# A change to a kernel

A Trainium2 kernel in raw Bass. Each change is traced through the code before it is run; then its result is given, and at the end why.

## The inputs

From the reference program:

~~~python
D_MODEL = 1024
BATCH = 1
SEQ = 1024
DEPTH = 1
DEC_BATCH = 8
DEC_SEQ = 8
PAST_LEN = 1024
PAGE_SIZE = 128
ATTN_GROUPS = ((128, 1), (512, 4), (2048, 16))
N_ATTN_GROUPS = len(ATTN_GROUPS)
HEADS_PER_GROUP = 8
HEAD_DIM = 64
A_WIDTH = HEADS_PER_GROUP * HEAD_DIM
ATTN_SCALE = HEAD_DIM ** -0.5
SSD_EXPAND = 2
D_INNER = SSD_EXPAND * D_MODEL
SSD_HEAD_DIM = 64
SSD_HEADS = D_INNER // SSD_HEAD_DIM
SSD_GROUPS = 4
SSD_HEADS_PER_GROUP = SSD_HEADS // SSD_GROUPS
SSD_STATE = 128
CONV_W = 4
CONV_DIM = D_INNER + 2 * SSD_GROUPS * SSD_STATE
SSD_CHUNK = 128
D_FF = ((8 * D_MODEL + 3 * 256 - 1) // (3 * 256)) * 256
N_IN = 3 * N_ATTN_GROUPS * A_WIDTH + D_INNER + CONV_DIM + SSD_HEADS + 2 * D_MODEL
RMS_EPS = 1e-6
kernel_name = 'hybrid_dilated_attn_ssd_step'
_drawn_inputs = setup_inputs
def setup_inputs(seed: int = 0) -> dict:
    key = jax.random.key(seed)
    ks = jax.random.split(key, 26)
    f32 = jnp.float32
    nrm = lambda k, shape, scale: jax.random.normal(k, shape, f32) * scale
    kv_shape = lambda w: (DEPTH, DEC_BATCH, min(w, PAST_LEN), 2, HEADS_PER_GROUP, HEAD_DIM)
    dt0 = jnp.exp(jax.random.uniform(ks[9], (DEPTH, SSD_HEADS), f32, np.log(1e-3), np.log(1e-1)))
    return {
        'x_prompt': nrm(ks[0], (BATCH, SEQ, D_MODEL), 1.0),
        'x_sample': nrm(ks[1], (DEC_BATCH, DEC_SEQ, D_MODEL), 1.0),
        'cache_kv_w128': nrm(ks[2], kv_shape(ATTN_GROUPS[0][0]), 1.0),
        'cache_kv_w512': nrm(ks[3], kv_shape(ATTN_GROUPS[1][0]), 1.0),
        'cache_kv_w2048': nrm(ks[4], kv_shape(ATTN_GROUPS[2][0]), 1.0),
        'state_conv': nrm(ks[5], (DEPTH, DEC_BATCH, CONV_W - 1, CONV_DIM), 1.0),
        'state_ssm': nrm(ks[6], (DEPTH, DEC_BATCH, SSD_HEADS, SSD_HEAD_DIM, SSD_STATE), 0.5),
        'pre_mix_norm': 1.0 + nrm(ks[7], (DEPTH, D_MODEL), 0.05),
        'w_in': nrm(ks[8], (DEPTH, D_MODEL, N_IN), D_MODEL ** -0.5),
        'conv_w': nrm(ks[10], (DEPTH, CONV_W, CONV_DIM), CONV_W ** -0.5),
        'conv_b': nrm(ks[11], (DEPTH, CONV_DIM), 0.02),
        'dt_bias': dt0 + jnp.log(-jnp.expm1(-dt0)),
        'a_log': jnp.log(jax.random.uniform(ks[12], (DEPTH, SSD_HEADS), f32, 1.0, 16.0)),
        'd_skip': 1.0 + nrm(ks[13], (DEPTH, SSD_HEADS), 0.1),
        'ssd_norm': 1.0 + nrm(ks[14], (DEPTH, D_INNER), 0.05),
        'w_attn_out': nrm(ks[15], (DEPTH, A_WIDTH, D_MODEL), A_WIDTH ** -0.5),
        'w_ssd_out': nrm(ks[16], (DEPTH, D_INNER, D_MODEL), D_INNER ** -0.5),
        'w_out': nrm(ks[17], (DEPTH, D_MODEL, D_MODEL), D_MODEL ** -0.5),
        'post_mix_norm': 1.0 + nrm(ks[18], (DEPTH, D_MODEL), 0.05),
        'pre_ffn_norm': 1.0 + nrm(ks[19], (DEPTH, D_MODEL), 0.05),
        'w_up': nrm(ks[20], (DEPTH, D_MODEL, 2 * D_FF), D_MODEL ** -0.5),
        'w_down': nrm(ks[21], (DEPTH, D_FF, D_MODEL), D_FF ** -0.5),
        'post_ffn_norm': 1.0 + nrm(ks[22], (DEPTH, D_MODEL), 0.05),
    }
def setup_inputs(seed=0):
    import zlib
    import numpy as np
    out = dict(_drawn_inputs(seed))
    spreads = {}
    factors = {}
    for name, (base, spread) in spreads.items():
        noise = np.random.default_rng([zlib.crc32(name.encode()), seed]).standard_normal(out[name].shape)
        drawn = base * np.exp(spread * noise) if base else spread * noise
        out[name] = jnp.asarray(drawn.astype(out[name].dtype))
    for name, factor in factors.items():
        out[name] = (out[name] * factor).astype(out[name].dtype)
    return out
~~~

## The kernel

This version passes the check below. Parts that the changes do not touch are left out, as marked.

~~~python
from contextlib import ExitStack
import concourse.bass as bass
from concourse import mybir
ACT = mybir.ActivationFunctionType
ALU = mybir.AluOpType
AX = mybir.AxisListType
F32 = mybir.dt.float32
F32R = mybir.dt.float32r
ds = bass.ds
P = 128
D = 1024
KD = D // P
SEQ = 1024
DB, DS = 8, 8
NS = DB * DS
T = SEQ + NS
NT = SEQ // P
PAST = 1024
HEADS, E_ = 8, 64
AW = HEADS * E_
ASC = E_ ** -0.5
GROUPS = ((128, 1), (512, 4), (2048, 16))
ROWS = tuple(min(w, PAST) for w, _ in GROUPS)
NG = len(GROUPS)
NJ = AW // P
# ... lines 26 to 49 left out
U_ATT = U_SSD + SG * SSD_USES
NGC = 2 * KD - GT * SG
U_SAM = U_ATT + NJ * NG * 3 + 3
# ... lines 53 to 67 left out
def trunk(nc, x_prompt, x_sample, cache0, cache1, cache2, state_conv, state_ssm, pre_mix_norm, w_in,
# ... lines 69 to 73 left out
    with ctx:
        def scratch(name, shape):
            return nc.dram_tensor(name, shape, F32, kind="Internal").ap()
        def sem(name):
            return ctx.enter_context(nc.semaphore(name))
        xt_scr = scratch("xt_scr", [P, KD, T])
        ba_scr = scratch("ba_scr", [P, KD, T])
        cum_scr = scratch("cum_scr", [SH, T])
        cl_scr = scratch("cl_scr", [SH, DB + 1])
        tok_scr = scratch("tok_scr", [P, SG, 9 * 4 * HG])
# ... lines 84 to 92 stand in the diff
            for s in shape[1:]:
                n *= s
            if off is None:
                off = base[0]
                base[0] += (n + 31) // 32 * 32
            return nc.alloc_sbuf_tensor_at(name, shape, dt, offset=off)
# ... lines 99 to 105 left out
        ident = at("ident", [P, P])
# ... lines 107 to 109 left out
        bmask = at("bmask", [P, 2 * DB])
# ... lines 111 to 116 stand in the diff
        ncg = at("ncg", [P, 6, 27])
        elg = at("elg", [P, 2, HG])
        small = at("small", [P, 128])
        R1 = base[0]
        base[0] += KD * T * 4
        X0 = base[0]
# ... lines 123 to 128 left out
        def region(start, name, items):
            out, o = [], start
            for nm, shape, dt in items:
                out.append(at(name + nm, shape, dt, off=o))
                n = 4
                for s in shape[1:]:
                    n *= s
                o += (n + 31) // 32 * 32
            return out, o
# ... lines 138 to 170 left out
        (s00, s01, e1, bcb, xe, e0, xtok, ytok, st), o = region(o, "ssd", [
            ("s00", [P, DB, P], F32), ("s01", [P, DB, P], F32), ("e1", [P, HG, P], F32), ("bcb", [P, 256], F32),
            ("xe", [P, 512], F32), ("e0", [P, HG, P], F32), ("xtok", [P, 512], F32), ("ytok", [P, 512], F32),
            ("st", [P, 512], F32)])
# ... lines 175 to 187 left out
        s0 = [s00, s01]
# ... lines 189 to 218 stand in the diff
        gx0, gx1, gr1 = at("gx0", [P, KD, T], off=X0), at("gx1", [P, KD, T], off=X1), at("gr1", [P, KD, T], off=R1)
        gates = [(gx0[:, :, 0:384], gx0[:, :, 384:768]), (gx1[:, :, 384:736], gx1[:, :, 736:T]), (gx0[:, :, 736:T], gr1[:, :, 0:352])]
        mH, mL = at("mH", [P, KD, T], F32R, off=X0), at("mL", [P, KD, T], F32R, off=X1)
# ... lines 222 to 237 left out
        ps = [ctx.enter_context(nc.psum_tensor(f"ps{i}", [P, 512], F32)) for i in range(8)]
        G, A = ps[0:3], ps[3:8]
# ... lines 240 to 259 left out
        g_free = [sem(f"g_free{c}") for c in range(3)]
# ... lines 261 to 278 left out
        def gff(c, use, rows=P):
# ... lines 280 to 287 left out
        vt_ready, vt_out, s_ready, s_min, p_done = sem("vt_ready"), sem("vt_out"), sem("s_ready"), sem("s_min"), sem("p_done")
# ... lines 289 to 295 stand in the diff
        sm_dve, sm_exp, sc_ready, spv_ready, aS_out, gate_sig = (sem("sm_dve"), sem("sm_exp"), sem("sc_ready"), sem("spv_ready"),
                                                                 sem("aS_out"), sem("gate_sig"))
# ... lines 298 to 303 left out
        def tokens(a, gr, i):
            if gr == 0:
                return a[:, i * P:(i + 1) * P]
            if gr == 1:
                return a[:, 512 * (i // 4) + i % 4:512 * (i // 4 + 1):4]
            return a[:, i * P:(i + 1) * P]
# ... lines 310 to 315 left out
        def blocks(gr, i):
            if gr == 0 and i:
                return [i - 1, i]
# ... lines 319 to 324 stand in the diff
        def k_tile(gr, i):
# ... lines 326 to 344 left out
        MG = 13
# ... lines 346 to 350 left out
        assert all(sum(n for part in COPIES for g, _, n in part if g == gr) == ROWS[gr] - DS for gr in range(NG))
# ... lines 352 to 362 left out
        def moved_gate(y):
# ... lines 364 to 369 stand in the diff
        wao = w_attn_out[0].rearrange("(k p) n -> p k n", p=P)
# ... lines 371 to 401 left out
        def _(sp):
# ... lines 403 to 411 left out
            sp.dma_start(alogr[:, :], a_log.partition_broadcast(P).rearrange("p a h -> p (a h)")).then_inc(par_in, 16)
# ... lines 413 to 421 left out
            def send_unit(j, gr):
                n = j * NG + gr
                sp.wait_ge(ob_out, NT * (n + 1) + 2)
                sp.wait_ge(vt_out, NT * (n + 1) + 2)
                pair = slice(2 * j, 2 * j + 2)
                def send(dst, src):
# ... lines 428 to 446 stand in the diff
                sp.dma_start(kvs[gr][0, ds(b, 1), r0:r0 + n].rearrange("b r k h e -> (b r) (k h e)"),
                             caches[gr][0, ds(b, 1), DS + r0:DS + r0 + n].rearrange("b r k h e -> (b r) (k h e)")).then_inc(copies, 16)
            def copy_part(b, k):
# ... lines 450 to 467 stand in the diff
            def load_v(b):
                sp.dma_start(vraw[:, 0, :], caches[0][0, ds(b, 1), :, 1].rearrange("b r h e -> (b r) (h e)")).then_inc(v_in, 16)
                load_rest(vraw, b, 1, v_in)
            def load_new(b):
                for gr in range(NG):
                    sp.dma_start(vnew[b % 2][DS * gr:DS * gr + DS, :],
                                 kvs[gr][0, ds(b, 1), ROWS[gr] - DS:ROWS[gr], 1].rearrange("b r h e -> (b r) (h e)")).then_inc(v_in, 16)
# ... lines 475 to 479 left out
            for stage, (first, rounds, chunks) in enumerate(stages()):
                per = len(chunks(0))
                if stage == 2:
                    for w in range(NG * NJ + 1):
                        for k in range(3):
                            src, kt, wd = att_chunks(w // NG)[3 * (w % NG) + k] if w < NG * NJ else gate_chunk(k)
# ... lines 486 to 491 left out
                            if k == 1 and w == 4:
                                sp.wait_ge(mk_out, 16)
                                sp.dma_start(maskS[:, :], mk_scr.unsqueeze(0).to_broadcast([P // DS, DS, 1176])).then_inc(mS_in, 16)
# ... lines 495 to 498 left out
                    def load_gate_chunk(y):
                        src, kt, wd = gate_chunk(y)
# ... lines 501 to 507 left out
                    tiles = NG * NJ * NT
                    sp.wait_ge(s_ready, tiles - NT)
                    sp.wait_ge(vt_ready, tiles - NT)
                    sp.wait_ge(kvn_out[0], 16 * 4)
# ... lines 512 to 537 stand in the diff
# ... lines 538 to 541 left out
                        load_new(b + 1)
                    load_proj(2)
                    sp.wait_ge(g_ready[0], U_SAM + DB)
# ... lines 545 to 551 stand in the diff
# ... lines 552 to 609 left out
        def _(pool):
# ... lines 611 to 746 left out
            pool.wait_ge(g_free[2], U_ATT + NJ * NG * 3)
# ... lines 748 to 751 left out
            for b in range(1, DB):
                queries(b, C_GATE + 6 + (b > 3) + (b > 4) + (b > 6))
                if b == 3:
                    pool.wait_ge(g_ready[0], U_SAM + 2)
                    split(C_GATE + 6, 0, KD, P, C_GATE + 6, guard=False)
                if b == 4:
                    pool.wait_ge(g_ready[1], U_SAM + 3)
                    split(C_GATE + 7, 0, KD, P, C_GATE + 7, guard=False)
                if b == 6:
                    pool.wait_ge(g_ready[0], U_SAM + 5)
                    split(C_PROJ, 0, NJ, 2 * P, C_PROJ, guard=False)
            pool.wait_ge(g_ready[1], U_SAM + 6)
# ... lines 764 to 770 stand in the diff
# ... lines 771 to 793 left out
        def _(act):
# ... lines 795 to 820 left out
            for i in range(NT + 2):
                if i <= NT:
                    r = P if i < NT else NS
                    src = xin[:, i, :] if i < NT else xins[:, :]
# ... lines 825 to 878 left out
            for g in range(SG):
# ... lines 880 to 924 left out
                for m in range(6):
# ... lines 926 to 940 left out
                    act.activation(cacc[:, 0:CWID - 3], cr[:, 3:CWID], ACT.Identity,
                                   bias=ccg[:, m, 28:29], scale=ccg[:, m, 27:28]).then_inc(conv_act, 1)
# ... lines 943 to 1026 left out
            def qkv_part(j, gr, i):
# ... lines 1028 to 1032 left out
                else:
                    smp = qkvs[:, k, gr, j, :] if isinstance(j, int) else qkvs[:, k, gr, ds(j, 1), :].rearrange("p a n -> p (a n)")
                    evac(c, u, [by_residue(gr, dst, 2, SEQ),
                                (smp, G[2][:, SEQ - TH[2][0]:T - TH[2][0]])])
# ... lines 1037 to 1042 stand in the diff
                w = TH[c][1] - TH[c][0]
# ... lines 1044 to 1046 left out
                act.copy(gbuf[n % 2][:, 0:w], G[bank][:, 0:w]).then_inc(g_free[bank], 1)
# ... lines 1048 to 1054 left out
            def unit(j, gr, nxt, merge=None, sets=()):
                n = j * 24 + 8 * gr
# ... lines 1057 to 1065 stand in the diff
                        kt = k_tile(gr, i)
                        ins = act.copy(vtok[gr][:, i, :], A[0][:, 0:P])
                        if kt is not None:
                            ins = act.copy(ktok[gr][:, kt, :], A[0][:, P:2 * P])
                        ins.then_inc(vt_out, 1)
                        if i // 2 < len(sets) and i % 2:
                            row_store(sets[i // 2])
                        act.wait_ge(s_min, n + i + 3)
# ... lines 1074 to 1080 stand in the diff
                    else:
                        moved_store(i, U_ATT + NJ * NG * 3 + i // 3 + 1, i % 3)
# ... lines 1083 to 1097 left out
            def keys_in(b, f):
                act.wait_ge(k_fill, 12 * b + f + 1)
                if b and f == 0:
# ... lines 1101 to 1112 stand in the diff
                act.wait_ge(sm_dve, 4 * b + 3)
                act.activation(sS[:, :], sS[:, :], ACT.Exp, scale=-1.0, bias=nm3[:, 3:4], accum_out=sden[:, 0:1]).then_inc(sm_exp, 1)
# ... lines 1115 to 1124 stand in the diff
                gate_fill(b, 3)
                act.wait_ge(spv_ready, b + 1)
                act.wait_ge(sm_dve, 4 * b + 4)
                act.activation(sO[:, :], A[3][:, 0:P], ACT.Copy, scale=sden[:, 1:2]).then_inc(sO_out, 1)
# ... lines 1129 to 1131 left out
            act.wait_ge(aS_out, DB)
            act.copy(aH[:, :, SEQ:T], aS[:, :, :]).then_inc(aH_ready, 1)
# ... lines 1134 to 1137 left out
            def mixed_high(c):
                for f in range(KD):
                    act.wait_ge(mix_step, 3 * (c * KD + f + 1))
                    act.copy(cols(mH[:, f, :], c), cols(accm[:, f, :], c)).then_inc(hH_ready, 1)
            def out_evict(c, m):
                n, w = c * KD + m, TH[c][1] - TH[c][0]
                src = RING6[n % 6][:, 0:w]
# ... lines 1145 to 1264 left out
        def _(dve):
# ... lines 1266 to 1273 left out
            for i in range(NT + 2):
                if i <= NT:
                    r = P if i < NT else NS
                    src = xin[:, i, :] if i < NT else xins[:, :]
# ... lines 1278 to 1292 left out
                if i >= 1:
# ... lines 1294 to 1298 left out
                    if t < NT:
                        for h in range(2):
                            part = (slice(None), slice(4 * h, 4 * h + 4), slice(t * P, (t + 1) * P))
# ... lines 1302 to 1344 left out
            for g in range(SG):
# ... lines 1346 to 1497 left out
                dve.tensor_tensor(sq4, xs[:, :, SEQ:T], xs[:, :, SEQ:T], ALU.mult).then_inc(ysum_smp, 1)
                for m in range(XT):
                    dve.tensor_scalar(yH[:, m, SEQ:T], xs[:, m, SEQ:T], sng[:, m:m + 1], None, ALU.mult).then_inc(yH_smp, 1)
# ... lines 1501 to 1503 left out
                dve.tensor_reduce(ysum[:, SEQ:T], sq4.rearrange("p m n -> p n m"), AX.X, ALU.add).then_inc(ysum_smp, 1)
# ... lines 1505 to 1511 left out
                    accumulate(k - 1)
# ... lines 1513 to 1530 stand in the diff
                        done(1)
                        dve.tensor_tensor(mmin[:, :, :], mmin[:, :, :], nm[:, :, 2, :], ALU.min).then_inc(mg, 1)
                    elif k == 3:
                        done(2)
                        dve.tensor_tensor(marg[:, :, :, :], mmin[:, :, :].unsqueeze(2).to_broadcast([P, NT, NG, 2]), nm,
                                          ALU.subtract).then_inc(mg, 1)
                    elif k == 4:
                        dve.wait_ge(mg_exp, j + 1)
                        alone(dve)
                        dve.tensor_tensor(mwd[:, :, :, :], marg[:, :, :, :], den, ALU.mult).then_inc(mg, 1)
                    elif k == 5:
                        done(4)
                        dve.tensor_tensor(mden[:, :, :], mwd[:, :, 0, :], mwd[:, :, 1, :], ALU.add).then_inc(mg, 1)
                    elif k == 6:
                        done(5)
                        dve.tensor_tensor(mden[:, :, :], mden[:, :, :], mwd[:, :, 2, :], ALU.add).then_inc(mg, 1)
                    elif k == 7:
                        done(6)
# ... lines 1549 to 1581 stand in the diff
                        dve.wait_ge(pt_ready, n + i)
# ... lines 1583 to 1589 stand in the diff
                unit(0, gr)
# ... lines 1591 to 1595 left out
            unit(NJ - 1, 1)
            unit(NJ - 1, 2, merge=2)
# ... lines 1598 to 1605 stand in the diff
                    f = 2 * j + 1
                    dve.wait_ge(k_fill, 12 * b + f + 1)
                    if b and j == 0:
# ... lines 1609 to 1615 stand in the diff
                dve.wait_ge(sc_ready, 2 * b + 2)
                score_min(b, 1, 152, 664, A[4]).then_inc(sm_dve, 1)
                dve.wait_ge(g_ready[2], U_SAM + b + 1)
                score_min(b, 2, 664, 1176, G[2]).then_inc(g_free[2], 1)
                dve.wait_ge(sm_dve, 4 * b + 2)
                dve.wait_ge(g_free[2], U_SAM + b + 1)
# ... lines 1622 to 1637 stand in the diff
                dve.wait_ge(k_fill, 12 * b + 12)
                for t, rows in ((0, P), (1, 24)):
                    ins = dve.tensor_copy(pts[0:rows, (8 + t) * NS:(9 + t) * NS].rearrange("p (x d) -> p x d", d=16),
                                          A[2][0:rows, t * P:(t + 1) * P].rearrange("p (x d) -> p x d", d=32)[:, :, 0:16])
# ... lines 1642 to 1648 stand in the diff
                    half = slice(64 * s, 64 * s + 64)
# ... lines 1650 to 1656 stand in the diff
                dve.wait_ge(ba_in[min(c, 1)], 16)
                for m in range(KD):
# ... lines 1659 to 1661 left out
                    part, ga = cols(accm[:, m, :], c), gates[c][0][:, m, :]
                    dve.tensor_tensor(part, part, gates[c][1][:, m, :], ALU.mult).then_inc(mix_step, 1)
                    dve.wait_ge(g_ready[c], U_PROJ + m + 1)
                    dve.tensor_tensor(ga, ga, RING6[n % 6][:, 0:TH[c][1] - TH[c][0]], ALU.mult).then_inc(g_free[c], 1)
                    dve.wait_ge(g_free[c], U_PROJ + m + 1)
                    dve.wait_ge(mix_step, 3 * n + 1)
                    dve.tensor_tensor(part, part, ga, ALU.add).then_inc(mix_step, 2)
            def mixed_low(c):
                for f in range(KD):
                    dve.wait_ge(hH_ready, 24 + c * KD + f + 1)
                    dve.tensor_tensor(cols(mL[:, f, :], c), cols(accm[:, f, :], c), cols(mH[:, f, :], c).bitcast(F32),
                                      ALU.subtract).then_inc(hL_ready, 1)
# ... lines 1674 to 1684 left out
            def x1_scale(c, f):
                w = TH[c][1] - TH[c][0]
                part = cols(m2[:, f, :], c)
                dve.scalar_tensor_tensor(out=part, in0=part, scalar=nrm[:, 8 + f:9 + f], in1=sE[c % 2][:, 0:w],
                                         op0=ALU.mult, op1=ALU.mult).then_inc(x1_mul, 1)
            def x1_add(c, f):
                part = cols(x1[:, f, :], c)
# ... lines 1692 to 1828 left out
        def _(pe):
# ... lines 1830 to 2078 left out
            def unit_gate(i):
                y, c = i // 3, i % 3
# ... lines 2081 to 2087 stand in the diff
                    if i < NT:
# ... lines 2089 to 2095 left out
                        if i // 2 < len(sets):
                            q = sets[i // 2]
                            for x in range(2):
                                mm = pe.transpose(A[0][0:NS, (2 + x) * P:(3 + x) * P],
                                                  qkvs[:, 1 + q % 2, q // 2, i % 2 * 2 + x, :], ident[:, :])
                        mm.then_inc(vt_ready, 1)
                        if i % 2 == 0:
                            pe.wait_ge(s_min, n + i + 2)
                            for t in (i, i + 1):
# ... lines 2105 to 2109 left out
                    if i <= NT:
                        if nxt is not None:
# ... lines 2112 to 2117 stand in the diff
                        pe.wait_ge(pt_out, n + i + 1)
# ... lines 2119 to 2123 left out
                    if i >= 2:
# ... lines 2125 to 2146 stand in the diff
                    p, k = q // KD, q % KD
                    x, c, bk = p // 3, p % 3, p % 2
                    if k == 0:
                        if c == 0:
                            pe.wait_ge(w_split, C_GATE + 3 + x + 2)
                        pe.wait_ge(g_free[bk], U_SAM + p // 2)
# ... lines 2153 to 2220 left out
            pe.wait_ge(ob_out, NG * NJ * NT + 2)
            for b in range(DB):
                pe.wait_ge(k_in, 96 * b + 96)
# ... lines 2224 to 2245 stand in the diff
                fill(b, 3)
                values(b)
                fill(b, 4)
                pe.wait_ge(sO_out, b + 1)
# ... lines 2250 to 2256 stand in the diff
                for m in range(KD):
# ... lines 2258 to 2336 left out
            done = []
            def job(kind, t):
# ... lines 2339 to 2355 left out
                else:
                    src = x1 if kind == "x" else m2
# ... lines 2358 to 2405 left out
~~~

## The check

Each version is built for the chip and then run in the instruction-level simulator with its race detector on. The run must end, and the outputs must be finite and agree with the reference within bounds. A version can fail by a data race, a semaphore race, a deadlock, NaN or inf, wrong values, a read of memory that it has not written, or a refusal by the build. The simulator fills memory that was never written with NaN and refuses most reads of bytes that still belong to an earlier tile.

## Change 1, to the kernel above

~~~diff
--- before.py
+++ after.py
@@ -84,9 +84,11 @@
         cc_scr = scratch("cc_scr", [P, CT, 29])
         nc_scr = scratch("nc_scr", [CT, P, 27])
         gate_scr = scratch("gate_scr", [2, KD, P, T])
-        o_scr = scratch("o_scr", [NJ, NG, SEQ, 132])
+        o_scr = scratch("o_scr", [NJ, NG, P, SEQ])
+        st_scr = scratch("st_scr", [NJ, NG, SEQ, 4])
+        mw_scr = scratch("mw_scr", [NJ, NG, 2, SEQ])
         mk_scr = scratch("mk_scr", [8, 1176])
-        a_scr = scratch("a_scr", [NJ - 1, P, NT, P])
+        a_scr = scratch("a_scr", [NJ - 1, P, SEQ])
         base = [1152]
         def at(name, shape, dt=F32, off=None):
             n = 4
@@ -111,6 +113,7 @@
         bsel = at("bsel", [P, DB // 2])
         nrm = at("nrm", [P, 48])
         eps = at("eps", [P, 1])
+        TRI0 = base[0]
         tri = at("tri", [P, P])
         tokg = at("tokg", [P, 9, 4, HG])
         ccg = at("ccg", [P, 6, 29])
@@ -189,30 +192,36 @@
         cdec = [at("cdec0", [P, HG, P], off=scan0), at("cdec1", [P, HG, P], off=T0 + 8192)]
         qkv = [[at(f"qkv{gr}{k}", [P, SEQ], off=X1 + (3 * gr + k) * SEQ * 4) for k in range(3)] for gr in range(NG)]
         qkvs = at("qkvs", [P, 3, NG, NJ, NS], off=X1 + 9 * SEQ * 4)
-        (ob0, ob1, ob2, vt0, vt1, vt2, kt0, kt1, kt2), o = region(R1, "at", [(f"o{i}", [P, NT, 132], F32) for i in range(3)] + [
-            (f"v{i}", [P, NT, P], F32) for i in range(3)] + [("k0", [P, 1, P], F32), ("k1", [P, 4, P], F32), ("k2", [P, NT, P], F32)])
+        (wb0, ob0, ob1, vt0, vt1, kt1, ob2, vt2, kt2), o = region(R1, "at", [
+            ("wb0", [P, SEQ], F32), ("o0", [P, SEQ], F32), ("o1", [P, SEQ], F32), ("v0", [P, NT, P], F32), ("v1", [P, NT, P], F32),
+            ("k1", [P, 4, P], F32), ("o2", [P, SEQ], F32), ("v2", [P, NT, P], F32), ("k2", [P, NT, P], F32)])
         assert o <= X0
-        obuf, vtok, ktok = [ob0, ob1, ob2], [vt0, vt1, vt2], [kt0, kt1, kt2]
+        wbc = at("wbc", [P, NG, SEQ], off=R1)
         (sb0, sb1, pt0, pt1, mask01, mask2, mk8), o = region(X0, "at", [
             ("s0", [P, 2, 256], F32), ("s1", [P, 2, 256], F32), ("p0", [P, 4, P], F32), ("p1", [P, 4, P], F32),
             ("mask01", [P, 256], F32), ("mask2", [P, P], F32), ("mk8", [DS, 1176], F32)])
+        (kt0, sg0, sg1, sg2), o = region(o, "at", [("k0", [P, 1, P], F32)] + [(f"sg{i}", [P, NT, 4], F32) for i in range(3)])
         sbuf, pt = [sb0, sb1], [pt0, pt1]
+        oT, vtok, ktok, stat = [ob0, ob1, ob2], [vt0, vt1, vt2], [kt0, kt1, kt2], [sg0, sg1, sg2]
         assert o <= X0 + 4 * NT * NJ * P
-        (mb, mmin, marg, mwd, mden, maskS), o = region(X0 + 4 * NT * NJ * P, "mg", [
-            ("b", [P, NT, NG, 132], F32), ("min", [P, NT, 2], F32), ("arg", [P, NT, NG, 2], F32), ("wd", [P, NT, NG, 2], F32), ("den", [P, NT, 2], F32),
-            ("maskS", [P, 1176], F32)])
+        (mo, mst, mmin, marg, mwd, mden, mrow, maskS), o = region(X0 + 4 * NT * NJ * P, "mg", [
+            ("o", [P, NG, SEQ], F32), ("st", [P, NT, NG, 4], F32), ("min", [P, NT, 2], F32), ("arg", [P, NT, NG, 2], F32),
+            ("wd", [P, NT, NG, 2], F32), ("den", [P, NT, 2], F32), ("row", [2 * NG * NT, P], F32), ("maskS", [P, 1176], F32)])
         assert o <= X1
-        atok = at("atok", [P, NT, NJ * P], off=X0)
+        mwt = at("mwt", [P, NG, 2, NT], off=X0 + 4 * NT * NJ * P + 4 * (NG * SEQ + NT * NG * 4 + NT * 2 + NT * NG * 2))
+        aT = at("aT", [P, NJ, SEQ], off=X0)
+        wbS = at("wbS", [P, NG, SEQ], off=X0)
         aH = at("aH", [P, NJ, T], F32R, off=H0)
         aL = at("aL", [P, NJ, T], F32R, off=H0 + NJ * T * 4)
         kraw, vraw = at("kraw", [P, 9, 512], off=X1), at("vraw", [P, 9, 512], off=X1 + 18432)
         kvn = [at(f"kvn{i}", [NS, 512], off=X1 + (2048 * i if i < 4 else 20480 + 2048 * (i - 4))) for i in range(2 * NG)]
-        kt_g0 = at("kt_g0", [P, NJ, P], off=R1)
-        kt_g1 = [at(f"kt_g1{j}", [P, 512], off=R1 + (2048, 4096, 6144, 12672)[j]) for j in range(NJ)]
-        kt_g2 = [at(f"kt_g2{j}", [P, 512], off=R1 + (14720, 16768, 18816, 24960)[j]) for j in range(NJ)]
-        pts, vnew = at("pts", [P, 10 * NS + 16], off=R1 + 8448), [at(f"vnew{i}", [24, 512], off=R1 + 20864 + 2048 * i) for i in range(2)]
-        sS, aS = at("sS", [P, 1176], off=R1 + 27008), at("aS", [P, NJ, NS], off=R1 + 31744)
-        qblk, sO = at("qblk", [P, NG, NS + 16], off=R1 + 32768), at("sO", [P, P], off=R1 + 34304)
+        kt_g0 = at("kt_g0", [P, NJ, P], off=R1 + 4096)
+        kt_g1 = [at(f"kt_g1{j}", [P, 512], off=R1 + 6144 + 2048 * j) for j in range(NJ)]
+        kt_g2 = [at(f"kt_g2{j}", [P, 512], off=R1 + 14336 + 2048 * j) for j in range(NJ)]
+        vnew = [at(f"vnew{i}", [24, 512], off=R1 + 22528 + 2048 * i) for i in range(2)]
+        sS, pts = at("sS", [P, 1176], off=R1 + 26624), at("pts", [P, 10 * NS + 16], off=R1 + 31328)
+        sO, aS = at("sO", [P, P], off=R1 + 33952), at("aS", [P, NJ, NS], off=R1)
+        qblk = at("qblk", [P, NG, NS + 16], off=TRI0)
         nm3, sden = small[:, 80:84], small[:, 86:88]
         gbuf = [at(f"gbuf{i}", [P, TH[0][1]], off=T0 + 11264 + i * TH[0][1] * 4) for i in range(2)]
         assert X1 + 9 * SEQ * 4 + 4 * 3 * NG * NJ * NS == T0 + 11264 and T0 + 11264 + 2 * TH[0][1] * 4 <= nc.sbuf_usable_end
@@ -289,7 +298,8 @@
         pt_ready, pt_out, pv_ready, ob_out = sem("pt_ready"), sem("pt_out"), sem("pv_ready"), sem("ob_out")
         unit_out = [sem(f"unit_out{i}") for i in range(NG)]
         mb_in, a_out, at_in = sem("mb_in"), sem("a_out"), sem("at_in")
-        mg, mg_exp, mt_ready, aH_ready, aL_ready = sem("mg"), sem("mg_exp"), sem("mt_ready"), sem("aH_ready"), sem("aL_ready")
+        mg, mg_exp, aH_ready, aL_ready = sem("mg"), sem("mg_exp"), sem("aH_ready"), sem("aL_ready")
+        mw_ready, mw_copied, mw_out, wb_in = sem("mw_ready"), sem("mw_copied"), sem("mw_out"), sem("wb_in")
         kvn_ev, kvn_out, mS_in = sem("kvn_ev"), [sem("kvn_out0"), sem("kvn_out1")], sem("mS_in")
         k_in, v_in, qb_ready, k_fill, kt_act, kt_dve = (sem("k_in"), sem("v_in"), sem("qb_ready"), sem("k_fill"),
                                                         sem("kt_act"), sem("kt_dve"))
@@ -319,6 +329,12 @@
             if gr == 1 and i >= 4:
                 return [i - 4, i]
             return [i]
+        def o_cols(gr, i):
+            if gr < 2:
+                return tokens(oT[gr], gr, i)
+            return oT[gr].rearrange("p (a r) -> p r a", r=16)[:, 2 * i:2 * i + 2, :]
+        def pv_half(i):
+            return A[4][:, i % 2 * P:i % 2 * P + P]
         def score_half(gr, i, s):
             o = i % 2 * 256
             return A[1 + s][:, o:o + P * len(blocks(gr, i))]
@@ -364,6 +380,8 @@
             return y % 2, SG + y // 2
         def stores_of(n):
             return 16 * (GT * SG + n // 3 + 1) + 1
+        def sends(gr, units):
+            return 16 * (4, 5, 7)[gr] * units + 1
         def chunk(c):
             return (c * P, P) if c < NT else (SEQ, NS)
         win = w_in[0].rearrange("(k p) n -> p k n", p=P)
@@ -428,19 +446,20 @@
                     sp.dma_start(dst, src).then_inc(unit_out[gr], 16)
                 def heads_of(kv, rows):
                     return kvp[gr][0, 0, rows, kv, pair, :].rearrange("t h e -> t (h e)")
+                send(o_scr[j, gr], oT[gr][:, :])
                 if gr == 0:
-                    send(o_scr[j, 0].rearrange("(i p) n -> p i n", p=P), obuf[0][:, :, :])
+                    send(st_scr[j, 0].rearrange("(i p) c -> p i c", p=P), stat[0][:, :, :])
                     send(heads_of(0, slice(0, P)), ktok[0][:, 0, :])
                     send(heads_of(1, slice(0, P)), vtok[0][:, NT - 1, :])
                 elif gr == 1:
                     for n in range(2):
-                        send(o_scr[j, 1, 512 * n:512 * n + 512].rearrange("(a r) c -> a r c", r=4), obuf[1][:, 4 * n:4 * n + 4, :])
+                        send(st_scr[j, 1, 512 * n:512 * n + 512].rearrange("(a r) c -> a r c", r=4), stat[1][:, 4 * n:4 * n + 4, :])
                     send(heads_of(0, slice(0, 512)).rearrange("(a r) c -> a r c", r=4), ktok[1][:, :, :])
                     send(heads_of(1, slice(0, 512)).rearrange("(a r) c -> a r c", r=4), vtok[1][:, 4:8, :])
                 else:
                     for r in range(2):
                         q = slice(64 * r, 64 * r + 64)
-                        send(o_scr[j, 2].rearrange("(a i r) c -> r a i c", i=NT, r=2)[r], obuf[2][q, :, :])
+                        send(st_scr[j, 2].rearrange("(a i r) c -> r a i c", i=NT, r=2)[r], stat[2][q, :, :])
                         send(heads_of(0, slice(0, SEQ)).rearrange("(a i r) c -> r a i c", i=NT, r=2)[r], ktok[2][q, :, :])
                         send(heads_of(1, slice(0, SEQ)).rearrange("(a i r) c -> r a i c", i=NT, r=2)[r], vtok[2][q, :, :])
             def copy_rows(gr, b, r0, n):
@@ -450,18 +469,18 @@
                 for gr, r0, n in COPIES[k]:
                     copy_rows(gr, b, r0, n)
             def merge_load(j):
-                sp.wait_ge(unit_out[0], 16 * 3 * (j + 1) + 1)
-                sp.wait_ge(unit_out[1], 16 * 4 * (j + 1) + 1)
-                sp.wait_ge(unit_out[2], 16 * 6 * (j + 1) + 1)
+                for gr in range(NG):
+                    sp.wait_ge(unit_out[gr], sends(gr, j + 1))
                 if j == 0:
                     sp.wait_ge(ba_out, 16)
                 else:
                     sp.wait_ge(a_out, 16 * j)
                 for gr in range(NG):
-                    sp.dma_start(mb[:, :, gr, :], o_scr[j, gr].rearrange("(i p) n -> p i n", p=P)).then_inc(mb_in, 16)
+                    sp.dma_start(mst[:, :, gr, :], st_scr[j, gr].rearrange("(i p) c -> p i c", p=P)).then_inc(mb_in, 16)
+                    sp.dma_start(mo[:, gr, :], o_scr[j, gr]).then_inc(mb_in, 16)
             def merge_store(j):
                 sp.wait_ge(mg, MG * (j + 1))
-                sp.dma_start(a_scr[j], mb[:, :, 0, 0:P]).then_inc(a_out, 16)
+                sp.dma_start(a_scr[j], mo[:, 0, :]).then_inc(a_out, 16)
             def load_k(b):
                 sp.dma_start(kraw[:, 0, :], caches[0][0, ds(b, 1), :, 0].rearrange("b r h e -> (b r) (h e)")).then_inc(k_in, 16)
                 load_rest(kraw, b, 0, k_in)
@@ -512,26 +531,26 @@
                     load_k(0)
                     for y in range(3, 7):
                         load_gate_chunk(y)
-                    send_unit(NJ - 1, 2)
-                    merge_store(2)
                     sp.wait_ge(s_ready, tiles)
                     sp.wait_ge(vt_ready, tiles)
                     sp.wait_ge(kvn_out[1], 16 * 2)
                     load_v(0)
+                    send_unit(NJ - 1, 2)
+                    merge_store(2)
+                    sp.wait_ge(unit_out[2], sends(2, NJ))
+                    load_new(0)
                     merge_load(NJ - 1)
-                    load_new(0)
                     for b in range(DB - 1):
                         sp.wait_ge(k_fill, 12 * b + 9)
                         load_k(b + 1)
                         if b == 0:
-                            sp.wait_ge(pv_ready, tiles)
-                            sp.wait_ge(a_out, 16 * (NJ - 1))
-                            for j in range(NJ - 1):
-                                sp.dma_start(atok[:, :, j * P:(j + 1) * P], a_scr[j]).then_inc(at_in, 16)
                             load_gate_chunk(7)
                         if b == 5:
                             load_proj(0)
                             sp.wait_ge(mg, MG * NJ)
+                            sp.wait_ge(a_out, 16 * (NJ - 1))
+                            for j in range(NJ - 1):
+                                sp.dma_start(aT[:, j, :], a_scr[j]).then_inc(at_in, 16)
                             for c in range(3):
                                 sp.wait_ge(gate_out[c], 16 * (GT * SG + 6) + 1)
                             load_gates(0, SG, KD - 1)
@@ -545,7 +564,7 @@
                     sp.dma_start(cols3(accm, 0), cols3(ba_scr, 0)).then_inc(ba_in[0], 16)
                     for c in range(3):
                         sp.wait_ge(gate_out[c], 32 * KD + 1)
-                    sp.wait_ge(mt_ready, NT)
+                    sp.wait_ge(aL_ready, NJ)
                     sp.wait_ge(g_free[2], U_SAM + DB)
                     sp.wait_ge(sm_dve, 4 * DB - 2)
                     load_gates(0, 0, SG)
@@ -764,7 +783,7 @@
             split(C_PROJ + 1, 0, NJ, 2 * P, C_PROJ + 1, guard=False)
             pool.wait_ge(g_ready[0], U_SAM + 8)
             split(C_PROJ + 2, 0, NJ, 2 * P, C_PROJ + 2, guard=False)
-            pool.wait_ge(aL_ready, NT + 1)
+            pool.wait_ge(aL_ready, NJ + 1)
             split(C_PROJ + 3, 0, NJ, 2 * P, C_PROJ + 3, guard=False, dst=(wpH, wpL))
             for m in range(KD):
                 if m < SPL:
@@ -1037,6 +1056,15 @@
             def merge_exp(j):
                 act.wait_ge(mg, j * MG + 3)
                 act.activation(marg[:, :, :, :], marg[:, :, :, :], ACT.Exp).then_inc(mg_exp, 1)
+            def merge_rows(j, src):
+                act.wait_ge(mw_ready, j + 1)
+                act.copy(mrow[:, :], src).then_inc(mw_copied, 1)
+                act.wait_ge(mw_copied, j + 1)
+                act.dma_start(mw_scr[j].rearrange("g s (i p) -> (g s i) p", p=P), mrow[:, :]).then_inc(mw_out, 16)
+            def merge_spread(j, dst):
+                act.wait_ge(mw_out, 16 * (j + 1))
+                for s in range(2):
+                    act.dma_start(dst[64 * s:64 * s + 64, :, :], mw_scr[j, :, s, :].partition_broadcast(64)).then_inc(wb_in, 16)
             def moved_store(n, use, bank):
                 y, c = n // 3, n % 3
                 k, m = moved_gate(y)
@@ -1057,9 +1085,15 @@
                 for i in range(NT + 1):
                     if i == 1 and merge is not None:
                         merge_exp(merge)
+                    if i == 4 and merge is not None:
+                        merge_rows(merge, A[4][0:2 * NG * NT, 3 * P:4 * P])
+                    if i == 5 and merge is not None:
+                        for q in range(2):
+                            act.wait_ge(unit_out[q], sends(q, merge + 2))
+                        merge_spread(merge, wbc)
                     if i < NT:
                         if i == 0:
-                            act.wait_ge(unit_out[gr], j * (48, 64, 96)[gr] + 1)
+                            act.wait_ge(unit_out[gr], sends(gr, j))
                         act.wait_ge(vt_ready, n + i + 1)
                         if i // 2 < len(sets):
                             act.copy(kvn[sets[i // 2]][:, 256 * (i % 2):256 * (i % 2) + 256], A[0][0:NS, 256:512]).then_inc(kvn_ev, 1)
@@ -1074,7 +1108,7 @@
                         w = P * len(blocks(gr, i))
                         for s in range(2):
                             ins = act.activation(sbuf[i % 2][:, s, 0:w], sbuf[i % 2][:, s, 0:w], ACT.Exp, scale=-1.0,
-                                                 bias=obuf[gr][:, i, 128 + s:129 + s], accum_out=obuf[gr][:, i, 130 + s:131 + s])
+                                                 bias=stat[gr][:, i, s:s + 1], accum_out=stat[gr][:, i, 2 + s:3 + s])
                         ins.then_inc(p_done, 1)
                     if nxt is not None:
                         qkv_part(*nxt, i)
@@ -1101,12 +1135,15 @@
                     act.wait_ge(g_ready[2], U_SAM + b)
                 dst = kt_g2[f // 2 - 1][:, :] if f else kt_g0[:, :, :].rearrange("p j n -> p (j n)")
                 act.copy(dst, A[f % 3][:, :]).then_inc(kt_act, 1)
-            act.wait_ge(unit_out[0], 16 * 3 * NJ + 1)
-            act.wait_ge(unit_out[1], 16 * 4 * NJ + 1)
+            act.wait_ge(unit_out[0], sends(0, NJ))
+            act.wait_ge(unit_out[1], sends(1, NJ))
+            act.wait_ge(mg, MG * (NJ - 1))
             for b in range(DB):
                 for f in (0, 2, 4):
                     keys_in(b, f)
                 gate_fill(b, 0)
+                if b == 2:
+                    merge_rows(NJ - 1, A[3][0:2 * NG * NT, 3 * P:4 * P])
                 for f in (6, 8):
                     keys_in(b, f)
                 gate_fill(b, 1)
@@ -1115,10 +1152,14 @@
                 if b == 1:
                     merge_exp(NJ - 1)
                 gate_fill(b, 2)
+                if b == 2:
+                    act.wait_ge(pv_ready, NG * NJ * NT)
+                    merge_spread(NJ - 1, wbS)
                 if b == DB - 1:
-                    for i in range(NT):
-                        act.wait_ge(mt_ready, i + 1)
-                        act.copy(aH[:, :, i * P:(i + 1) * P], G[i % 2][:, :].rearrange("p (j n) -> p j n", j=NJ)).then_inc(aH_ready, 1)
+                    act.wait_ge(at_in, 16 * (NJ - 1))
+                    act.wait_ge(mg, MG * NJ)
+                    for j in range(NJ):
+                        act.copy(aH[:, j, 0:SEQ], aT[:, j, :]).then_inc(aH_ready, 1)
                 act.wait_ge(k_fill, 12 * b + 11)
                 act.copy(pts[:, 4 * NS:8 * NS].rearrange("p (x d) -> p x d", d=16),
                          A[1][:, :].rearrange("p (x d) -> p x d", d=32)[:, :, 0:16]).then_inc(kt_act, 1)
@@ -1513,18 +1554,18 @@
                 accumulate(len(OUT_ORDER) - 1)
                 dve.drain().then_inc(acc_add, 1)
             dve.wait_ge(amask, 2)
-            UNIT_STEPS = {0: (1, 3), 2: (4, 6), 3: (7, 8), 4: (9, 9), 5: (10, 10), 6: (11, 11), 7: (12, 12), 8: (13, 13)}
-            nm, den = mb[:, :, :, 128:130], mb[:, :, :, 130:132]
+            UNIT_STEPS = {0: (1, 3), 2: (4, 8), 7: (9, 9), 8: (10, 11), 9: (12, 13)}
+            nm, den = mst[:, :, :, 0:2], mst[:, :, :, 2:4]
             def merge_ops(j, first, last):
                 def done(k):
                     dve.wait_ge(mg, j * MG + k)
                     alone(dve)
                 def grow(gr):
-                    o = mb[:, :, gr, 0:P].rearrange("p i (s e) -> p i s e", e=64)
-                    dve.tensor_tensor(o, o, marg[:, :, gr, :].unsqueeze(3).to_broadcast([P, NT, 2, 64]), ALU.mult).then_inc(mg, 1)
+                    w = wbS if j == NJ - 1 else wbc
+                    dve.tensor_tensor(mo[:, gr, :], mo[:, gr, :], w[:, gr, :], ALU.mult).then_inc(mg, 1)
                 for k in range(first, last + 1):
                     if k == 1:
-                        dve.wait_ge(mb_in, j * 48 + 48)
+                        dve.wait_ge(mb_in, 96 * (j + 1))
                         alone(dve)
                         dve.tensor_tensor(mmin[:, :, :], nm[:, :, 0, :], nm[:, :, 1, :], ALU.min).then_inc(mg, 1)
                     elif k == 2:
@@ -1549,33 +1590,30 @@
                         dve.reciprocal(mden[:, :, :], mden[:, :, :]).then_inc(mg, 1)
                     elif k == 8:
                         done(7)
-                        dve.tensor_tensor(marg[:, :, :, :], marg[:, :, :, :], mden[:, :, :].unsqueeze(2).to_broadcast([P, NT, NG, 2]),
-                                          ALU.mult).then_inc(mg, 1)
+                        dve.tensor_tensor(mwt[:, :, :, :].rearrange("p g s i -> p i g s"), marg[:, :, :, :],
+                                          mden[:, :, :].unsqueeze(2).to_broadcast([P, NT, NG, 2]), ALU.mult).then_inc(mg, 1)
                     elif k <= 11:
-                        done(8)
+                        dve.wait_ge(wb_in, 32 * (j + 1))
                         grow(k - 9)
                     elif k == 12:
                         done(10)
-                        dve.tensor_tensor(mb[:, :, 0, 0:P], mb[:, :, 0, 0:P], mb[:, :, 1, 0:P], ALU.add).then_inc(mg, 1)
+                        dve.tensor_tensor(mo[:, 0, :], mo[:, 0, :], mo[:, 1, :], ALU.add).then_inc(mg, 1)
                     else:
                         done(12)
-                        out = mb[:, :, 0, 0:P]
-                        if isinstance(j, int) and j == NJ - 1:
-                            out = atok[:, :, j * P:(j + 1) * P]
-                        dve.tensor_tensor(out, mb[:, :, 0, 0:P], mb[:, :, 2, 0:P], ALU.add).then_inc(mg, 1)
+                        dve.tensor_tensor(aT[:, j, :] if j == NJ - 1 else mo[:, 0, :], mo[:, 0, :], mo[:, 2, :], ALU.add).then_inc(mg, 1)
             def unit(j, gr, merge=None):
                 n = j * 24 + 8 * gr
                 for i in range(NT + 2):
                     if i < NT:
                         if i == 0:
-                            dve.wait_ge(unit_out[gr], j * (48, 64, 96)[gr] + 1)
+                            dve.wait_ge(unit_out[gr], sends(gr, j))
                         dve.wait_ge(s_ready, n + i - i % 2 + 2)
                         alone(dve)
                         w = P * len(blocks(gr, i))
                         mask = mask2[:, :] if gr == 2 else mask01[:, 256 - w:256]
                         for s in range(2):
                             ins = dve.tensor_tensor_reduce(sbuf[i % 2][:, s, 0:w], score_half(gr, i, s), mask,
-                                                           -ASC, 3e38, ALU.add, ALU.min, obuf[gr][:, i, 128 + s:129 + s])
+                                                           -ASC, 3e38, ALU.add, ALU.min, stat[gr][:, i, s:s + 1])
                         ins.then_inc(s_min, 1)
                     if 1 <= i <= NT:
                         w = 2 * P * len(blocks(gr, i - 1))
@@ -1583,7 +1621,8 @@
                         dve.tensor_copy(pt[(i - 1) % 2][:, :, :].rearrange("p a b -> p (a b)")[:, 0:w], A[3][:, 0:w]).then_inc(pt_out, 1)
                     if i >= 2:
                         dve.wait_ge(pv_ready, n + i - 1)
-                        dve.tensor_copy(obuf[gr][:, i - 2, 0:P], A[4][:, 0:P]).then_inc(ob_out, 1)
+                        pv = pv_half(i)
+                        dve.tensor_copy(o_cols(gr, i - 2), pv if gr < 2 else pv.rearrange("p (r a) -> p r a", r=2)).then_inc(ob_out, 1)
                     if merge is not None:
                         merge_ops(merge, *UNIT_STEPS.get(i, (1, 0)))
             for gr in range(NG):
@@ -1598,8 +1637,8 @@
             def score_min(b, part, lo, hi, bank):
                 return dve.tensor_tensor_reduce(sS[:, lo:hi], bank[:, 0:hi - lo], maskS[:, lo:hi], -ASC, 3e38,
                                                 ALU.add, ALU.min, nm3[:, part:part + 1])
-            dve.wait_ge(unit_out[0], 16 * 3 * NJ + 1)
-            dve.wait_ge(unit_out[1], 16 * 4 * NJ + 1)
+            dve.wait_ge(unit_out[0], sends(0, NJ))
+            dve.wait_ge(unit_out[1], sends(1, NJ))
             dve.wait_ge(mS_in, 16)
             for b in range(DB):
                 for j in range(NJ):
@@ -1609,7 +1648,7 @@
                         dve.wait_ge(g_ready[2], U_SAM + b)
                     dve.tensor_copy(kt_g1[j][:, :], A[f % 3][:, :]).then_inc(kt_dve, 1)
                 if b == 0:
-                    dve.wait_ge(unit_out[2], 16 * 6 * NJ + 1)
+                    dve.wait_ge(unit_out[2], sends(2, NJ))
                     dve.memset(pts[:, 9 * NS:10 * NS + 16], 0.0)
                 dve.wait_ge(sc_ready, 2 * b + 1)
                 score_min(b, 0, 0, 152, A[3]).then_inc(sm_dve, 1)
@@ -1622,16 +1661,14 @@
                 dve.tensor_reduce(nm3[:, 3:4], nm3[:, 0:3], AX.X, ALU.min).then_inc(sm_dve, 1)
                 if b == 1:
                     merge_ops(NJ - 1, 1, 3)
-                if b == 2:
+                if b == 3:
                     merge_ops(NJ - 1, 9, 11)
                 dve.wait_ge(sm_exp, b + 1)
                 dve.reciprocal(sden[:, 1:2], sden[:, 0:1]).then_inc(sm_dve, 1)
                 if b == DB - 1:
-                    for i in range(NT):
-                        part = slice(i * P, (i + 1) * P)
-                        dve.wait_ge(aH_ready, i + 1)
-                        dve.tensor_tensor(aL[:, :, part], G[i % 2][:, :].rearrange("p (j n) -> p j n", j=NJ),
-                                          aH[:, :, part].bitcast(F32), ALU.subtract).then_inc(aL_ready, 1)
+                    for j in range(NJ):
+                        dve.wait_ge(aH_ready, j + 1)
+                        dve.tensor_tensor(aL[:, j, 0:SEQ], aT[:, j, :], aH[:, j, 0:SEQ].bitcast(F32), ALU.subtract).then_inc(aL_ready, 1)
                 dve.wait_ge(k_fill, 12 * b + 10)
                 dve.tensor_copy(pts[:, 0:4 * NS].rearrange("p (x d) -> p x d", d=16),
                                 A[0][:, :].rearrange("p (x d) -> p x d", d=32)[:, :, 0:16]).then_inc(kt_dve, 1)
@@ -1642,7 +1679,7 @@
                 ins.then_inc(kt_dve, 1)
                 if b == 1:
                     merge_ops(NJ - 1, 4, 8)
-                if b == 2:
+                if b == 3:
                     merge_ops(NJ - 1, 12, 13)
                 dve.wait_ge(sOt_ready, b + 1)
                 for s in range(2):
@@ -1650,7 +1687,7 @@
                     ins = dve.tensor_copy(aS[half, :, b * DS:(b + 1) * DS],
                                           A[3][half, P:2 * P].rearrange("p (j x) -> p j x", j=NJ)[:, :, DS * s:DS * s + DS])
                 ins.then_inc(aS_out, 1)
-            dve.wait_ge(aH_ready, NT + 1)
+            dve.wait_ge(aH_ready, NJ + 1)
             dve.tensor_tensor(aL[:, :, SEQ:T], aS[:, :, :], aH[:, :, SEQ:T].bitcast(F32), ALU.subtract).then_inc(aL_ready, 1)
             def mix(c):
                 dve.wait_ge(gates_in, 16 * (6, 8, 10)[c])
@@ -2081,7 +2118,10 @@
                 if c == 0:
                     pe.wait_ge(w_split, C_GATE + y + 2)
                 product(c, U_ATT + NJ * NG * 3 + y + 1, (C_GATE + y) % SPL, KD, P, 0, P, hH, hL)
-            def unit(j, gr, nxt, sets=()):
+            def merge_turn(j, dst):
+                pe.wait_ge(mg, MG * j + 8)
+                pe.transpose(dst, mwt[:, :, :, :].rearrange("p g s i -> p (g s i)"), ident[:, :]).then_inc(mw_ready, 1)
+            def unit(j, gr, nxt, sets=(), merge=None):
                 n = j * 24 + 8 * gr
                 qT, kT, vT = qkv[gr]
                 for i in range(NT + 2):
@@ -2112,6 +2152,8 @@
                             qkv_part(*nxt, i)
                         else:
                             unit_gate(i)
+                    if i == 3 and merge is not None:
+                        merge_turn(merge, A[4][0:2 * NG * NT, 3 * P:4 * P])
                     if 1 <= i <= NT:
                         nb = len(blocks(gr, i - 1))
                         pe.wait_ge(p_done, n + i)
@@ -2125,22 +2167,21 @@
                         bl = blocks(gr, i - 2)
                         pe.wait_ge(pt_out, n + i + 1)
                         pe.wait_ge(vt_out, n + i + 1)
-                        pe.wait_ge(ob_out, n + i)
-                        for s in range(2):
-                            for b, t in enumerate(bl):
-                                mm = pe.matmul(A[4][:, 64 * s:64 * s + 64],
-                                               pt[i % 2][:, s * len(bl) + b, :], vtok[gr][:, t, 64 * s:64 * s + 64],
-                                               start=b == 0, stop=b == len(bl) - 1)
+                        pe.wait_ge(ob_out, n + i - 1)
+                        for b, t in enumerate(bl):
+                            for s in range(2):
+                                mm = pe.matmul(pv_half(i)[64 * s:64 * s + 64, :], vtok[gr][:, t, 64 * s:64 * s + 64],
+                                               pt[i % 2][:, s * len(bl) + b, :], start=b == 0, stop=b == len(bl) - 1)
                         mm.then_inc(pv_ready, 1)
             for i in range(9):
                 qkv_part(0, 0, i)
             for j in range(NJ - 1):
                 unit(j, 0, (j, 1))
                 unit(j, 1, (j, 2))
-                unit(j, 2, (j + 1, 0))
+                unit(j, 2, (j + 1, 0), merge=j - 1 if j else None)
             unit(NJ - 1, 0, (NJ - 1, 1))
             unit(NJ - 1, 1, (NJ - 1, 2), sets=(0, 1, 2, 3))
-            unit(NJ - 1, 2, None, sets=(4, 5))
+            unit(NJ - 1, 2, None, sets=(4, 5), merge=NJ - 2)
             def fill(b, s):
                 a = steps_before(b, s)
                 for q in range(a, a + FILL.get((b, s), 0)):
@@ -2224,22 +2265,13 @@
                 for f in range(5):
                     keys_of(b, f)
                 fill(b, 0)
+                if b == 2:
+                    merge_turn(NJ - 1, A[3][0:2 * NG * NT, 3 * P:4 * P])
                 for f in range(5, 9):
                     keys_of(b, f)
                 fill(b, 1)
                 scores(b)
                 fill(b, 2)
-                if b == DB - 1:
-                    pe.wait_ge(mg, MG * NJ)
-                    pe.wait_ge(at_in, 16 * (NJ - 1))
-                    pe.wait_ge(g_free[0], U_SAM + DB)
-                    pe.wait_ge(g_free[1], U_SAM + DB - 1)
-                    for i in range(NT):
-                        if i >= 2:
-                            pe.wait_ge(aL_ready, i - 1)
-                        for j in range(NJ):
-                            mm = pe.transpose(G[i % 2][:, j * P:(j + 1) * P], atok[:, i, j * P:(j + 1) * P], ident[:, :])
-                        mm.then_inc(mt_ready, 1)
                 pe.wait_ge(sm_exp, b + 1)
                 for f in range(9, 12):
                     probs(b, f)
@@ -2250,7 +2282,7 @@
                 pe.transpose(A[3][:, P:2 * P], sO[:, :], ident[:, :]).then_inc(sOt_ready, 1)
                 fill(b, 5)
             pe.sem_inc(g_ready[1], 1)
-            pe.wait_ge(aL_ready, 2 * NJ + 1)
+            pe.wait_ge(aL_ready, NJ + 1)
             for c in range(3):
                 pe.wait_ge(g_free[c], U_PROJ)
             for c in range(3):
~~~

### Trace

1. Hunks in order.
 - Scratch: `o_scr` becomes [NJ,NG,P,SEQ]; `st_scr` and `mw_scr` are new; `a_scr` becomes [NJ-1,P,SEQ].
 - SBUF: `TRI0` is new. R1 is re-laid with wb0, oT and the v/k tiles, and `wbc` aliases its start. In X0, `kt0` and `stat` move in, and `aT` and `wbS` alias it. The merge region gains `mo`, `mst`, `mrow` and the alias `mwt`. Sample buffers move, and `qblk` goes to TRI0.
 - Semaphores: `mt_ready` goes; `mw_ready, mw_copied, mw_out, wb_in` come.
 - Helpers: `o_cols`, `pv_half` (two 128-column pieces of A[4]) and `sends`.
 - SP: sends, merge loads, `load_new(0)` and the `aT` loads are reordered. Pool: the aL_ready count changes.
 - ACT: `merge_rows`, `merge_spread` and the aH copies. DVE: merge steps 8 to 13, PV eviction and aL.
 - PE: `merge_turn`; PV is transposed and waits `ob_out, n + i - 1`; the late atok transposes go.

2. Space. R1 holds KD*T*4 = 34816 bytes. The new list is 4096·3 + 4096·2 + 2048 + 4096·3 = 34816, exactly to X0. The first X0 list is 4096+4096+1024+512+4704+512+384 = 15328, under 16384. The merge list is 12288+384+64+192+192+64+512+4704 = 18400, so it ends at X0+34784, under X1 if X1 = X0+34816. `mwt` starts 4*(3072+96+16+48) in, which is exactly `mwd`, 192 bytes. Steps 5 and 6 are the last reads of `mwd` and step 8 waits `done(7)`. No overlap fault.

3. Sample buffers: aS R1+0..1024, kt_g0 4096..6144, kt_g1 to 14336, kt_g2 to 22528, vnew to 26624, sS to 31328, pts to 33952, sO to 34464. All are disjoint and inside R1. kt_g0, written by ACT, lands on `wbc`, last read by the grows of merge 2; ACT waits `mg, MG * (NJ - 1)` first. vnew lands on ob2, and SP waits `unit_out[2], sends(2, NJ)` before `load_new(0)`. sS lands on vt2/kt2, and DVE waits the same count at b=0. aS is written by DVE, the engine that last read `wbc`. `qblk` over tri/tokg takes 960 of 1664 bytes; the last reads of tri are in left-out lines.

4. Counts. Group 0 sends o, st, k, v = 4; group 1 sends 1+2+2 = 5; group 2 sends 1+2·3 = 7. `sends` says (4,5,7). A merge load makes 6 DMAs, and `mb_in` waits 96*(j+1). The spread makes 2, and `wb_in` waits 32*(j+1). Steps 1..13 match MG = 13. aL_ready is NJ+1 = 5 at Pool and PE. These agree.

5. Values. The old PV gave [query, 64]. The new one has stationary `vtok` [keys,64], moving `pt` [keys,queries], and output rows 64s..64s+63. For group 2, `o_cols` takes residues 2i, 2i+1 with 64 positions each, and `pv` is split as (r a). For group 1, tokens step by 4, and st_scr uses "(a r)". `mwt` is read as (g s i), 48 rows, and `mw_scr` is stored as (g s i) p. Broadcasting s to partitions 64s.. matches the head halves. In the two-block case, start matmuls for s=0 and s=1 are interleaved. The Trainium skill's PSUM page says `first_mm` clears the bank only over the quadrants written, and these are 0-1 against 2-3. The sums survive.

6. Could `wbc` overwrite unsent oT? In unit(j,2), merge=j-1, ACT waits `unit_out[q], sends(q, merge + 2)`, which is unit j of groups 0 and 1. Closed. The next write to ob0 is by DVE after its grows.

7. Deadlock in a middle unit: DVE i=2 does steps 4..8, PE i=3 turns, ACT i=4 copies, ACT i=5 spreads, and DVE i=7 waits `wb_in`. Each needs only earlier indices. Last merge: DVE steps at b=1, turn at b=2, spread at b=2, grows at b=3, aT loads at SP b=5. wbS covers aT[0..2], and SP waits `mg, MG * NJ` before loading those. No cycle shows in the printed lines.

8. PSUM bank A[4]. The old PE wait was `ob_out, n + i`. With the offset of 2 seen in `ob_out, NT * (n + 1) + 2`, that meant all earlier tiles had been evicted before PV of tile i-2. The new wait `n + i - 1` leaves tile i-3 possibly uneaten. At n=0, i=4: PE writes half 0 (tile 2) after ob_out ≥ 3, i.e. tile 0 evicted; DVE may still be reading half 1 (tile 1). Bytes differ; both are bank 7, all quadrants.

9. Does another wait order them? DVE step 3 issues s_min for tile 3, then pt_out for tile 2, then the tile-1 eviction. PE before PV(2) waits `pt_out, n + i + 1` = 5, which is tile 2's pt copy. It also waits p_done 4, from ACT's exp of tile 3, which follows s_min. All of these precede the tile-1 eviction on the DVE queue. `vt_out` is from ACT. Nothing printed orders the read against the write; the left-out qkv lines might delay PE but the seen ones use ACT and G banks. By contrast, the scores share A[1]/A[2] halves, yet the waits `s_ready, n + i - i % 2 + 2` and `s_min, n + i + 2` move them in pairs, so PE and DVE never share those banks.

10. A second case in the same bank: `merge_turn` writes A[4] columns 384..511, rows 0..47. DVE's tile-0 read precedes mg step 8, so that write is ordered after it. But ACT's `merge_rows` reads these columns at i=4 after `mw_ready` only. PE meanwhile goes on at i=3 to PV of tile 1, and at i=4 (needing only p_done n+4, issued at ACT i=3) to PV of tile 2, both into A[4] quadrants 0-1. No wait of PE names `mw_copied`. This read and those writes are unordered too. The skill states that a TensorE write with a ScalarE or VectorE read in one bank and quadrant collides even at disjoint columns.

11. Is the sample-phase turn in A[3] alike? DVE's aS copy for b=1 comes before its eviction of key block 1 for b=2. ACT's `merge_rows` precedes its own f=6 and f=8 evictions, on which scores should depend through `kt_act`; PE's own waits there are left out. That site looks serialised.

12. Weighing: layout, counts, merge arithmetic and buffer reuse close. What remains is A[4], shared by PE writes with DVE reads from the first unit on, and with ACT reads from unit(1,2), without a wait. The forecast is a PSUM bank conflict reported as a race. The doubt is whether the detector judges by bank or by byte, since the bytes themselves are properly ordered.

Verdict before the run: it fails with a data race (chance of passing: 36 in 100).

### Result

The version failed with a data race.

~~~text
PsumBankConflict: PSUM bank conflict (core 0): PE WRITE(ps7) and the earlier DVE READ(ps7) both use PSUM bank 7, partitions 0-31, and nothing orders them: the earlier instruction is DVE instruction #1033 and engine PE is only synchronized with DVE instructions through #1032.
Prior Instruction I-7884 : DVE TensorCopy wait:S[pv_ready]>=1 out=[dt.float32@ato0_149_set:[[1024, 128], [1, 128]]] in=[dt.float32@ps7_set:[[512, 128], [1, 128]]]  update:S[ob_out]++1
Current Instruction I-17569 :  PE Matmult wait:S[ob_out]>=2 out=[dt.float32@ps7_set+128:[[512, 64], [1, 128]]] in=[dt.float32@atp1_161_set:[[512, 128], [1, 128]], dt.float32@atv0_151_set:[[1024, 128], [1, 64]]] start_tensor_calc=True stop_tensor_calc=False tile_size=(128, 64) tile_position=(0, 0) 
~~~

## Trying a fix

Steps 8 and 9 found it: PE's tile-1 Matmult into ps7+128 waits only ob_out>=2, while DVE's tile-0 TensorCopy (pv_ready>=1) raises ob_out to 3. The wait `n + i - 1` must return to `n + i`. Step 10's unordered ACT read, and its A[3] counterpart, need `mw_copied` waits.

~~~diff
--- before.py
+++ after.py
@@ -2155,4 +2155,5 @@
                     if i == 3 and merge is not None:
                         merge_turn(merge, A[4][0:2 * NG * NT, 3 * P:4 * P])
+                        pe.wait_ge(mw_copied, merge + 1)
                     if 1 <= i <= NT:
                         nb = len(blocks(gr, i - 1))
@@ -2168,5 +2169,5 @@
                         pe.wait_ge(pt_out, n + i + 1)
                         pe.wait_ge(vt_out, n + i + 1)
-                        pe.wait_ge(ob_out, n + i - 1)
+                        pe.wait_ge(ob_out, n + i)
                         for b, t in enumerate(bl):
                             for s in range(2):
@@ -2271,4 +2272,6 @@
                     keys_of(b, f)
                 fill(b, 1)
+                if b == 2:
+                    pe.wait_ge(mw_copied, NJ)
                 scores(b)
                 fill(b, 2)
~~~

Every PV write now follows all earlier A[4] evictions, and PE resumes after ACT's row copy. ACT reaches that copy after its i=3 work, which needs only PE work issued before the turn, so no printed cycle appears. The sample wait stands before `scores(b)`, after ACT's prerequisites. The remaining risk is a fault hidden behind the first one: the reused R1 and X0 space, the DMA order on SP, or a read of `tri` in left-out lines. Chance of passing: 64 in 100.

The patched version passed the check.

The run confirms that the three waits satisfy the check; the patched version was not run on a chip. Restoring `n + i` cures the reported fault but gives up the overlap of PV with eviction, so `pv_half` buys none. Neither `mw_copied` wait was tested alone. That the A[3] site should "need" one is a guess at left-out PE waits, as is part of the deadlock argument. Nothing printed there orders `merge_turn` after DVE's `aS` copy for b=1.

## Why change 1 failed

The deciding rule is bank and quadrant, given by both the message and the Trainium skill's PSUM page. Before the change the wait `n + i` protected these lines: with the offset of 2 in `ob_out`, it put every earlier eviction ahead of the next PV.

On a chip, harm comes when the two overlap: that page measures a TensorE write against a VectorE read in one bank and quadrant as `PSUM_COLLISION` with wrong read data, disjoint columns included.

The trace in hindsight. The forecast of failure was right. Steps 8 and 9 decided it. Step 8's example, i=4, is a valid later pair; the checker met i=3 first.

Step 10 is false in "needing only p_done n+4": PV of tile 2 also waits `pt_out` n+5, `vt_out` n+5 and `ob_out` n+3. None of these follows ACT's `merge_rows`, so its second fault stands on the printed lines, though no run reported it. The patched version waits on `mw_copied` before the next PV.

Step 11 rested on left-out PE waits, so the printed lines neither prove nor refute it. The result settles step 12's doubt: for two different engines in PSUM the detector judges by bank and partitions, not by byte, since the two instructions of the message use disjoint columns.

To carry over. When a change splits one PSUM bank by columns or loosens a wait on it, check that any two accesses by different engines to the same bank and quadrant are still ordered, one way or the other. Disjoint columns do not separate them; different quadrants or different banks do.
